# A change to a kernel

A Trainium2 kernel in raw Bass. Each change is traced through the code before it is run; then its result is given, and at the end why.

## The inputs

From the reference program:

~~~python
D_MODEL = 1024
BATCH = 1
SEQ = 2048
DEPTH = 1
CHUNK = 64
Q_BLOCK = 128
N_MEM = 256
EPS = 1e-6
ROPE_THETA = 500000.0
SB_HEADS = 8
SB_HEAD_DIM = D_MODEL // 16
SB_WIDTH = SB_HEADS * SB_HEAD_DIM
DF_HEADS = 4
DF_QK_DIM = D_MODEL // 32
DF_V_DIM = 2 * DF_QK_DIM
DF_WIDTH = DF_HEADS * DF_V_DIM
DF_ROT_DIMS = DF_QK_DIM // 4
MEM_HEADS = 4
MEM_HEAD_DIM = D_MODEL // 16
MEM_WIDTH = MEM_HEADS * MEM_HEAD_DIM
MIX_WIDTH = SB_WIDTH + DF_WIDTH + MEM_WIDTH
PROJ_SIZES = (SB_WIDTH, SB_WIDTH, SB_WIDTH, SB_WIDTH,
              2 * DF_HEADS * DF_QK_DIM, 2 * DF_HEADS * DF_QK_DIM,
              DF_WIDTH, DF_WIDTH,
              MEM_WIDTH, MEM_WIDTH)
PROJ_WIDTH = sum(PROJ_SIZES)
kernel_name = 'hymba_stickbreak_diffattn_memxattn_block'
_drawn_inputs = setup_inputs
def setup_inputs(seed: int = 0) -> dict:
    key = jax.random.key(seed)
    ks = jax.random.split(key, 12)
    f32 = jnp.float32
    x = jax.random.normal(ks[0], (BATCH, SEQ, D_MODEL), f32)
    mem = jax.random.normal(ks[1], (BATCH, N_MEM, D_MODEL), f32)
    offset = jax.random.randint(ks[2], (BATCH, 1), 0, 4096, dtype=jnp.int32)
    positions = (offset + jnp.arange(SEQ, dtype=jnp.int32)[None, :]).astype(jnp.int32)
    w_in = jax.random.normal(ks[3], (DEPTH, D_MODEL, PROJ_WIDTH), f32) * D_MODEL ** -0.5
    w_mem_kv = jax.random.normal(ks[4], (DEPTH, D_MODEL, 2 * MEM_WIDTH), f32) * D_MODEL ** -0.5
    w_out = jax.random.normal(ks[5], (DEPTH, MIX_WIDTH, D_MODEL), f32) * MIX_WIDTH ** -0.5
    g_pre = 1.0 + 0.02 * jax.random.normal(ks[6], (DEPTH, D_MODEL), f32)
    g_post = 1.0 + 0.02 * jax.random.normal(ks[7], (DEPTH, D_MODEL), f32)
    g_mem = 1.0 + 0.02 * jax.random.normal(ks[8], (DEPTH, D_MODEL), f32)
    g_subln = 1.0 + 0.02 * jax.random.normal(ks[9], (DEPTH, DF_V_DIM), f32)
    df_lambda = 0.1 * jax.random.normal(ks[10], (DEPTH, 4, DF_QK_DIM), f32)
    return {'x': x, 'mem': mem, 'positions': positions, 'w_in': w_in, 'w_mem_kv': w_mem_kv,
            'w_out': w_out, 'g_pre': g_pre, 'g_post': g_post, 'g_mem': g_mem,
            'g_subln': g_subln, 'df_lambda': df_lambda}
def setup_inputs(seed=0):
    import zlib
    import numpy as np
    out = dict(_drawn_inputs(seed))
    spreads = {}
    factors = {'g_post': 4.056, 'g_mem': 8.0, 'g_subln': 5.688, 'df_lambda': 4.744}
    for name, (base, spread) in spreads.items():
        noise = np.random.default_rng([zlib.crc32(name.encode()), seed]).standard_normal(out[name].shape)
        drawn = base * np.exp(spread * noise) if base else spread * noise
        out[name] = __import__('jax').numpy.asarray(drawn.astype(out[name].dtype))
    for name, factor in factors.items():
        out[name] = (out[name] * factor).astype(out[name].dtype)
    return out
~~~

## The kernel

This version passes the check below. Parts that the changes do not touch are left out, as marked.

~~~python
from contextlib import ExitStack
import math
import numpy as np
import concourse.bass as bass
from concourse import mybir
F32 = mybir.dt.float32
F32R = mybir.dt.float32r
BF16 = mybir.dt.bfloat16
I32 = mybir.dt.int32
ACT = mybir.ActivationFunctionType
ALU = mybir.AluOpType
AXX = mybir.AxisListType.X
P = 128
D = 1024
S = 2048
DC = D // P
SB = S // P
TQ = 512
NT = S // TQ
NMEM = 256
EPS = 1e-6
HD = 64
SB_H, DF_H, M_H = 8, 4, 4
DQ = 32
V_W = (SB_H + DF_H) * HD
WIDE, NARROW = 256, 128
N_V, N_G = V_W // WIDE, D // WIDE
C_SB = N_V + N_G
C_MK = C_SB + SB_H
C_X = C_MK + 4
NEG = -1e30
Z_MAX = 44.0
THETA = 500000.0
LAMBDA_INIT = 0.8 - 0.6 * math.exp(-0.3 * 0)
SB_STEPS = [(t, kb, max(0, kb - 4 * t)) for t in range(NT) for kb in range(4 * t + 4)]
N_ST = len(SB_STEPS)
SB_LAST = {t: max(i for i, s in enumerate(SB_STEPS) if s[0] == t) for t in range(NT)}
Z_BANK = (0, 1, 2, 3, 6)
SB_LEAD = 5
SB_PROJECT = ((0, 3, 14), (1, 0, 25), (1, 1, 32), (1, 2, 39))
SB_SPLIT = 18
SB_MULS = [i for i, s in enumerate(SB_STEPS) if s[1] > 0]
X_ITEMS = [(kind, k, n) for kind, k in (("m", 0), ("d", 0), ("d", 1), ("m", 1), ("d", 2), ("d", 3)) for n in range(NT)]
N_X = len(X_ITEMS) // NT
X_SLOT = (-1, -1, 0, 1, 3, 4, 5, 6, 7, 8, 9, 10, 12, 13, 14, 15, 17, 18, 19, 20, 22, 23, 24, 25)
X_BANK = (7, 5)
X_PAIRED = 6
X_AT = {s: [e for e in range(len(X_ITEMS)) if X_SLOT[e] == s] for s in range(-3, 40)}
X_D = [e for e, item in enumerate(X_ITEMS) if item[0] == "d"]
X_M = [e for e, item in enumerate(X_ITEMS) if item[0] == "m"]
X_SPLIT = {X_SLOT[NT * k + NT - 1]: k + 1 for k in range(N_X - 1)}
N_MT = (M_H // 2) * SB
N_SL = DF_H * SB // 2
UNITS = 6
GROUPS = (4, 4, 3, 3, 3)
GROUP_AT = tuple(sum(GROUPS[:g]) for g in range(len(GROUPS)))
N_GR = len(GROUPS)
PAIR = (SB + 1) * P
KEYS = 8 * P
def df_pair(s):
    k = s % (SB // 2)
    return s // (SB // 2), SB - 1 - k, k
def df_units(s):
    h, big, small = df_pair(s)
    return ([(big, first, first, keys, m) for m in range(2) for first, keys in ((0, KEYS), (KEYS, (big + 1) * P - KEYS))]
            + [(small, (big + 1) * P, 0, (small + 1) * P, m) for m in range(2)])
def df_blocks(s, g):
    h, big, small = df_pair(s)
    every = [(0, big, kb) for kb in range(big + 1)] + [(1, small, kb) for kb in range(small + 1)]
    return every[GROUP_AT[g]:GROUP_AT[g] + GROUPS[g]]
EVAC_ACT = (0, 2, 4)
def evacs(G, on_act):
    return sum((g % N_GR in EVAC_ACT) == on_act for g in range(G))
OUT_ROWS = [row for k in range(SB // 2) for row in (SB - 1 - k, k)]
WO_SLOT = {5 + 3 * k: k for k in range(DC)}
def build(nc, x, mem, positions, w_wide, w_narrow, w_out, g_pre, g_post, g_mem, g_subln,
          df_lambda, const_sq, const_col, out):
    ctx = ExitStack()
    with ctx:
        def sb(name, shape, dt, stack=ctx):
            return stack.enter_context(nc.sbuf_tensor(name, shape, dt))
        def sem(name):
            return ctx.enter_context(nc.semaphore(name))
        def dram(name, shape):
            return nc.dram_tensor(name, shape, F32, kind="Internal").ap()
        v_scr = dram("v_scr", (SB_H + DF_H, S, HD))
        gate_scr = dram("gate_scr", (S, D))
        y_scr = dram("y_scr", (S, D))
        rot_scr = dram("rot_scr", (2, P, S))
        qk_scr = dram("qk_scr", (DF_H, 2, P, S))
        ident = sb("ident", [P, P], F32)
# ... lines 92 to 101 left out
        with ExitStack() as a:
            p2 = sb("p2", [P, 2, PAIR], F32, a)
            at = sb("at", [P, 3, TQ], F32, a)
            osb = sb("osb", [P, 2, 4, HD], F32, a)
            osq = sb("osq", [P, 4, HD], F32, a)
# ... lines 107 to 113 left out
        ps = ctx.enter_context(nc.psum_tensor("ps", [P, 8, 512], F32))
# ... lines 115 to 128 left out
                sb_s = sb("sb_s", [P, S], F32R, a)
# ... lines 130 to 161 left out
        def w_hi(cols, dc):
            return w_hl[:, dc * cols:(dc + 1) * cols]
        def w_lo(cols, dc):
            return w_hl[:, (DC + dc) * cols:(DC + dc + 1) * cols]
        def raw(cols, dc):
            return w_raw[:, dc * cols:(dc + 1) * cols]
        spare = w_hl[:, 2 * DC * NARROW:].rearrange("p (a u n) -> p a u n", a=2, u=2)
        hi_tmp, lo_tmp = spare[:, 0], spare[:, 1]
        X_SUM, X_SRC = 4, 5
        psf = ps[:].rearrange("p b n -> p (b n)")
        def m_col(k, i):
            return small[:, 8 + 8 * k + 2 * (i % 4):10 + 8 * k + 2 * (i % 4)]
        def m_values(k):
            return ps[:, 2 * ((k + 1) % 2), NMEM:NMEM + 2 * HD]
        def df_ps(j):
            return psf[:, (j % 3) * KEYS:(j % 3 + 1) * KEYS]
        def df_stat(s, k, n=1):
            return small[:, 128 + 20 * (s % 3) + k:128 + 20 * (s % 3) + k + n]
        def df_rc(b):
            return small[:, 192 + 4 * (b % 3):196 + 4 * (b % 3)]
        def df_tmp(k, n):
            return small[:, 208 + k:208 + k + n]
        cos_sin = (w_raw[:, DC * NARROW:].rearrange("p (a n) -> p a n", a=2), cs_odd)
        def norm_col(k, t):
            return small[:, 8 + 8 * k + 2 * (t % 4):9 + 8 * k + 2 * (t % 4)]
        def col(k, u, n=1):
            return small[:, 8 + 8 * k + 4 * u:8 + 8 * k + 4 * u + n]
# ... lines 189 to 195 left out
        pos_in, trig_ch, trig_val, trig_out = sem("pos_in"), sem("trig_ch"), sem("trig_val"), sem("trig_out")
        sp_ps, sp_act, sp_dve = sem("sp_ps"), sem("sp_act"), sem("sp_dve")
        sb_z, sb_e, sb_ln, sb_sp, sb_hi, sb_lo, sb_cum, sb_w, sb_o, sb_acc, sb_ch = (
            sem("sb_" + n) for n in ("z", "e", "ln", "sp", "hi", "lo", "cum", "w", "o", "acc", "ch"))
# ... lines 200 to 231 left out
        def _(sp):
# ... lines 233 to 239 left out
            def load_x(t):
                if t >= 4:
                    sp.wait_ge(h_rows, t - 3)
                sp.dma_start(xb[:, t % 4, :], x[t * P:(t + 1) * P, :]).then_inc(x_in[t % 4], 16)
            def store_v(c, b):
                sp.wait_ge(vg_ok, 8 * c + 8 + b + 1)
                for r in range(2):
                    sp.dma_start(v_rows[4 * c:4 * c + 4, :, 2 * b + r, :].rearrange("h p d -> p h d"),
                                 ring[:, b % 2, r * WIDE:(r + 1) * WIDE].rearrange("p (h d) -> p h d", h=4)
                                 ).then_inc(vg_out[b % 2], 16)
# ... lines 250 to 271 left out
            def store_gates(c):
                for b in range(8):
                    sp.wait_ge(vg_ok, c * 8 + (N_V * 8 + 8 + b + 1))
                    for r in range(2):
                        s = (2 * b + r) * P
                        sp.dma_start(gate_scr[s:s + P, bass.ts(c, WIDE)],
                                     ring[:, b % 2, r * WIDE:(r + 1) * WIDE]).then_inc(vg_out[b % 2], 16)
            with sp.Fori(0, N_G - 1) as c:
                sp.wait_ge(w_lo_ok, c * DC + (N_V + 1) * DC)
                sp.dma_start(w_raw[:], w_wide[c + (N_V + 1)]).then_inc(w_raw_in, 16)
                store_gates(c)
            sp.wait_ge(w_lo_ok, C_SB * DC)
            sp.dma_start(w_raw_n, w_narrow[0]).then_inc(w_raw_in, 16)
            sp.wait_ge(trig_val, 2)
# ... lines 286 to 291 left out
            def load_v(h, first, end):
                sp.dma_start(v1[:, first:end, 0:HD], v_rows[h][:, first:end, :]).then_inc(sb_v[first > 0], 16)
            def stick(h, more):
                sp.wait_ge(w_lo_ok, h * DC + (C_SB + 1) * DC)
                sp.dma_start(w_raw_n, w_narrow[h + 1]).then_inc(w_raw_in, 16)
                for t in range(NT):
                    if t == NT - 1 and more:
                        sp.wait_ge(sb_o, h * N_ST + (1 + SB_STEPS.index((NT - 1, 4, 0))))
                        load_v(h + 1, 0, 4)
                        sp.wait_ge(sb_o, h * N_ST + (1 + N_ST))
                        load_v(h + 1, 4, SB)
                    sp.wait_ge(sb_acc, 1 + h * N_ST + (SB_LAST[t] + 1))
                    sp.dma_start(y_rows[t][:, :, bass.ts(h, HD)], acc[:, t % 2]).then_inc(sb_yout[t % 2], 16)
# ... lines 305 to 314 left out
            for c in range(C_MK, C_X + 1):
                sp.wait_ge(w_lo_ok, (c + 1) * DC)
                sp.dma_start(w_raw_n, w_narrow[c + 1 - C_SB]).then_inc(w_raw_in, 16)
            def load_cos_sin(f):
                if f >= 2:
                    sp.wait_ge(df_t1, f - 1)
                    sp.wait_ge(df_t2, f - 1)
                n = X_ITEMS[X_D[f]][2]
                for q in range(2):
                    sp.dma_start(cos_sin[f % 2][:, q, :], rot_scr[q, :, n * TQ:(n + 1) * TQ]).then_inc(df_cs[f % 2], 16)
            def store_qk(f):
                _, h, n = X_ITEMS[X_D[f]]
                cols = slice(n * TQ, (n + 1) * TQ)
                sp.wait_ge(df_hi, f + 1)
                sp.dma_start(qk_scr[h, 0, :, cols], hi_tmp[:, f % 2, :].bitcast(F32)).then_inc(qk_out[f % 2], 16)
                sp.wait_ge(df_lo, f + 1)
                sp.dma_start(qk_scr[h, 1, :, cols], lo_tmp[:, f % 2, :].bitcast(F32)).then_inc(qk_out[f % 2], 16)
            def load_qk(h):
                u, half = h % 2, S // 2
                for part, dst, row, first in ((0, df_k, 2 * DQ, 0), (0, df_q, 0, half), (1, df_k, 2 * DQ, half), (2, df_q, 0, 0)):
                    cols = slice(first, first + half)
                    for r, hl in enumerate((0, 1, 0) if dst is df_k else (0, 0, 1)):
                        sp.dma_start(dst[u][r * DQ:(r + 1) * DQ, :, cols].bitcast(F32),
                                     qk_scr[h, hl, row:row + 2 * DQ, cols].rearrange("(m p) s -> p m s", m=2)
                                     ).then_inc(df_in[u][part], 16)
            def load_df_v(h):
                dst = v2[:] if h % 2 else v1[:, :, 0:HD]
                sp.dma_start(dst, v_rows[h + SB_H]).then_inc(df_v[h % 2], 16)
            for f in range(2):
                load_cos_sin(f)
            for slot in range(N_MT + 4):
                if slot - 1 in X_SPLIT and X_SPLIT[slot - 1] + 1 < N_X:
                    k = X_SPLIT[slot - 1] + 1
                    sp.wait_ge(w_lo_ok, (C_X + k) * DC)
                    sp.dma_start(w_raw_n, w_narrow[C_X + k - C_SB]).then_inc(w_raw_in, 16)
                i = slot - 3
                if 0 <= i < N_MT:
# ... lines 352 to 361 left out
                if slot == X_SLOT[-1] + 3:
                    for u in range(2):
                        sp.wait_ge(qk_out[u], 32 * NT // 2)
                    sp.wait_ge(x_pj, len(X_ITEMS))
                    load_qk(0)
# ... lines 367 to 372 left out
            def load_wo(k):
                if k >= 2:
                    sp.wait_ge(wo_lo_ok, k - 1)
                sp.dma_start(w_raw[:, (k % 2) * D:(k % 2 + 1) * D], w_out[k * P:(k + 1) * P, :]).then_inc(wo_in[k % 2], 16)
            def load_y(i):
                row, first = OUT_ROWS[i], (DF_H - 1) * SB // 4
                if i == 0:
                    for q in range(2):
                        sp.wait_ge(sb_yout[q], 1 + 16 * SB_H * NT // 2)
                        sp.wait_ge(m_yout[q], 16 * N_MT // 2)
                    sp.wait_ge(df_yout[1], 64 * first // 2)
                    sp.wait_ge(df_z, (DF_H - 1) * 8 * UNITS)
                if i < 4:
                    sp.wait_ge(df_yout[0], 64 * (first // 2 + 1))
                sp.dma_start(gb[:, i % 4, :], gate_scr[row * P:(row + 1) * P, :]).then_inc(o_in[i % 4], 16)
                sp.dma_start(yb[:, i % 4, :], y_scr[row * P:(row + 1) * P, :]).then_inc(o_in[i % 4], 16)
# ... lines 389 to 414 left out
            def load_xr(i):
                if i >= 2:
                    sp.wait_ge(o_fin, i - 1)
                sp.dma_start(xr[:, i % 2, :], x[OUT_ROWS[i] * P:(OUT_ROWS[i] + 1) * P, :]).then_inc(o_xr[i % 2], 16)
            def store(i):
                sp.wait_ge(o_fin, i + 1)
                sp.dma_start(out[OUT_ROWS[i] * P:(OUT_ROWS[i] + 1) * P, :], ob[:, i % 2, :]).then_inc(o_out[i % 2], 16)
# ... lines 422 to 435 left out
        def _(pe):
            pe.wait_ge(const_ok, 6)
            def transposes(t):
                pe.wait_ge(h_rows, t + 1)
                for dc in range(DC):
                    if dc % 4 == 0 and t >= 2:
                        pe.wait_ge(ht_lo_ok, 2 * (t - 2) + dc // 4 + 1)
                    mm = pe.transpose(ps[:, 2 * (t % 2) + dc // 4, (dc % 4) * P:(dc % 4 + 1) * P],
                                      hb[:, t % 3, dc * P:(dc + 1) * P], ident[:])
                mm.then_inc(ht_ps, 1)
# ... lines 446 to 467 left out
            with pe.Fori(1, N_V + N_G) as c:
                for b in range(8):
# ... lines 470 to 481 left out
                    mm.then_inc(vg_ps, 1)
            def project(c, n, bank, done, part=None):
                for dc in range(DC) if part is None else range(2 * part, 2 * part + 2):
                    if n == 0:
                        pe.wait_ge(w_lo_ok, c * DC + (dc + 1))
                    cols = slice(n * TQ, (n + 1) * TQ)
                    pe.matmul(ps[:, bank, :], w_hi(NARROW, dc), ht_hi[:, dc, cols], start=(dc == 0), stop=False)
                    pe.matmul(ps[:, bank, :], w_hi(NARROW, dc), ht_lo[:, dc, cols], start=False, stop=False)
                    mm = pe.matmul(ps[:, bank, :], w_lo(NARROW, dc), ht_hi[:, dc, cols], start=False, stop=(dc == DC - 1))
                    if n == NT - 1 and dc < DC - 1:
                        mm.then_inc(w_free, 1)
                if part in (None, 3):
                    mm.then_inc(done, 1)
            def sb_scores(h, i):
                t, kb, j0 = SB_STEPS[i % N_ST]
                if kb == 0:
                    n = i // N_ST * NT + t + 1
                    pe.wait_ge(sp_act, h * 12 + 3 * n)
                    pe.wait_ge(sp_dve, h * 8 + 2 * n)
                if i >= 5:
                    pe.wait_ge(sb_w, h * N_ST + (i - 4))
                z = ps[:, Z_BANK[i % 5], j0 * P:TQ]
                cols = slice(t * TQ + j0 * P, (t + 1) * TQ)
                diag = kb >= 4 * t
                pe.matmul(z, sb_s[:, kb * P:(kb + 1) * P], sb_ma[:, cols], start=True, stop=False)
                mm = pe.matmul(z, sb_s[:, kb * P:(kb + 1) * P], sb_mb[:, cols], start=False, stop=True)
                if diag:
                    mm = pe.matmul(ps[:, Z_BANK[i % 5], j0 * P:(j0 + 1) * P], ident_b[:], sb_mask[:], start=False, stop=True,
                                   skip_group_check=True)
                mm.then_inc(sb_z, 1)
            def sb_sums(h, i):
                j0 = SB_STEPS[i % N_ST][2]
                pe.wait_ge(sb_lo, h * N_ST + (i + 1))
                for part in (sp_hi, ring_r):
                    mm = pe.matmul(ps[:, Z_BANK[i % 5], j0 * P:TQ], negtri[:], part[:, i % 4, j0 * P:TQ], start=False, stop=True,
                                   skip_group_check=True)
                mm.then_inc(sb_cum, 1)
            def sb_values(h, i):
                t, kb, j0 = SB_STEPS[i % N_ST]
                if i % N_ST == 0:
                    pe.wait_ge(sb_v[0], h * 16 + (16 * (i // N_ST) + 16))
                if i == SB_STEPS.index((1, 4, 0)):
                    pe.wait_ge(sb_v[1], h * 16 + 16)
                pe.wait_ge(sb_acc, 1 + h * N_ST + max(0, i - 1))
                pe.wait_ge(sb_w, h * N_ST + (i + 1))
                for j in range(j0, 4):
                    mm = pe.matmul(ps[:, 4 + i % 2, j * (HD + 1):(j + 1) * (HD + 1)], ring[:, 4 + i % 2, j * P:(j + 1) * P],
                                   v1[:, kb, :], start=True, stop=True)
                mm.then_inc(sb_o, 1)
            pe.wait_ge(vg_ok, 8 * (N_V + N_G + 1))
            def sb_slot(h, i, more):
                for ahead, n, at in SB_PROJECT:
                    if at <= i < at + 4 and (more or not ahead):
                        if i == at:
                            k = ahead * NT + n
                            pe.wait_ge(sp_act, h * 12 + 3 * k)
                            pe.wait_ge(sp_dve, h * 8 + 2 * k)
                        project(h + (C_SB + ahead), n, 7, sp_ps, i - at)
                if more or i < N_ST:
                    sb_scores(h, i)
                if 3 <= i and (more or i < N_ST + 3):
                    sb_sums(h, i - 3)
                if 4 <= i and (more or i < N_ST + 4):
                    sb_values(h, i - 4)
            for n in range(2):
                if n:
                    pe.wait_ge(sp_act, 3)
                    pe.wait_ge(sp_dve, 2)
                project(C_SB, n, 7, sp_ps)
            pe.wait_ge(sb_zero, 1)
            for i in range(SB_LEAD):
                if i == 0:
                    pe.wait_ge(sp_act, 6)
                    pe.wait_ge(sp_dve, 4)
                if i < 4:
                    project(C_SB, 2, 7, sp_ps, i)
                sb_slot(0, i, True)
            with pe.Fori(0, SB_H - 1) as h:
                for i in range(SB_LEAD, SB_LEAD + N_ST):
                    sb_slot(h, i, True)
            for i in range(SB_LEAD, SB_LEAD + N_ST):
                sb_slot(SB_H - 1, i, False)
            for b in range(2):
                pe.wait_ge(mm_h, b + 1)
                for dc in range(DC):
                    if dc % 4 == 0 and b == 1:
                        pe.wait_ge(mm_lo, dc // 4 + 1)
                    mm = pe.transpose(ps[:, dc // 4, (dc % 4) * P:(dc % 4 + 1) * P], mem_h[:, dc * P:(dc + 1) * P], ident[:])
                mm.then_inc(mm_ps, 1)
            pe.wait_ge(mm_lo, 4)
            for k in range(4):
                if k >= 2:
                    pe.wait_ge(mm_ka, k - 1)
                    pe.wait_ge(mm_kd, 2)
                for dc in range(DC):
                    pe.wait_ge(w_lo_ok, (C_MK + k) * DC + dc + 1)
                    for b in range(2 if k >= 2 else 1):
                        first, end = dc == 0, dc == DC - 1
                        if k < 2:
                            dst, rows = ps[:, 2 + k, 0:NMEM], slice(0, NMEM)
                            pe.matmul(dst, w_hi(NARROW, dc), mt_hi[:, dc, rows], start=first, stop=False)
                            pe.matmul(dst, w_hi(NARROW, dc), mt_lo[:, dc, rows], start=False, stop=False)
                            mm = pe.matmul(dst, w_lo(NARROW, dc), mt_hi[:, dc, rows], start=False, stop=end)
                        else:
                            dst, rows = ps[:, 2 * k + b, 0:P], slice(b * P, (b + 1) * P)
                            pe.matmul(dst, mt_hi[:, dc, rows], w_hi(NARROW, dc), start=first, stop=False)
                            pe.matmul(dst, mt_hi[:, dc, rows], w_lo(NARROW, dc), start=False, stop=False)
                            mm = pe.matmul(dst, mt_lo[:, dc, rows], w_hi(NARROW, dc), start=False, stop=end)
                    if dc < DC - 1:
                        mm.then_inc(w_free, 1)
                mm.then_inc(mm_kv, 1)
            def x_project(e):
                if e >= 2:
                    differential = sum(x <= e - 2 for x in X_D)
                    if e - 2 in X_D:
                        pe.wait_ge(df_x, differential)
                    else:
                        pe.wait_ge(m_qlo, e - 1 - differential)
                project(C_X + e // NT, X_ITEMS[e][2], X_BANK[e % 2], x_pj)
            def x_exchange(f):
                pe.wait_ge(df_t2, f)
                pe.wait_ge(df_x, f + 1)
                pe.matmul(ps[:, X_PAIRED, :], rotperm[:], ring[:, X_SRC, :], start=True, stop=True).then_inc(df_px, 1)
            pe.wait_ge(mm_kd, 2)
            pe.wait_ge(mm_ka, 4)
            for e in X_AT[-1]:
# ... lines 608 to 645 left out
            def df_scores(s, j):
# ... lines 647 to 650 left out
                U = s * UNITS + j
# ... lines 652 to 669 left out
            def wait_evac(G):
                if G % N_GR in EVAC_ACT:
                    pe.wait_ge(df_at_a, evacs(G + 1, True))
                else:
                    pe.wait_ge(df_at_d, evacs(G + 1, False))
            def df_turn(s, g):
                if not 0 <= s < N_SL:
                    return
                G = s * N_GR + g
# ... lines 679 to 689 left out
            def df_values(G):
# ... lines 691 to 699 left out
                for n, (r, row, kb) in enumerate(df_blocks(s, g)):
                    o0 = (2 * (s % 2) + r) * P
                    v = v2[:, kb, :] if h % 2 else v1[:, kb, 0:HD]
                    mm = pe.matmul(ps[0:HD, 7, o0:o0 + P], v, at[:, G % 3, n * P:(n + 1) * P], start=(kb == 0), stop=(kb == row))
                mm.then_inc(df_o, 1)
            def df_turn_back(s):
                if s % 2 or not 0 <= s < N_SL:
                    return
                b = s // 2
                pe.wait_ge(df_oc, b + 1)
                wait_evac((2 * b + 3) * N_GR - 1 if 2 * b + 3 <= N_SL else N_SL * N_GR - 1)
                for r4 in range(4):
                    mm = pe.transpose(ps[:, 6, r4 * HD:(r4 + 1) * HD], ots[:, r4 * P:(r4 + 1) * P], ident[0:HD, 0:HD])
                mm.then_inc(df_ot, 1)
# ... lines 714 to 731 left out
            def out_transposes(i):
                u = i % 2
                pe.wait_ge(o_yg, i + 1)
                for dc in range(DC):
                    if dc % 4 == 0 and i >= 2:
                        pe.wait_ge(o_tlo, 2 * (i - 2) + dc // 4 + 1)
                    mm = pe.transpose(ps[:, 2 * u + dc // 4, (dc % 4) * P:(dc % 4 + 1) * P],
                                      yb[:, i % 4, dc * P:(dc + 1) * P], ident[:])
                mm.then_inc(o_tps, 1)
            def out_products(i):
                u = i % 2
                pe.wait_ge(o_tlo, 2 * i + 2)
                for g in range(2):
                    if i >= 2:
                        pe.wait_ge(o_n, 2 * (i - 2) + g + 1)
                    dst, cols = ps[:, 4 + 2 * u + g, :], slice(g * 512, (g + 1) * 512)
                    for dc in range(DC):
                        pe.matmul(dst, yt_hi[:, u, dc, :], wo_hi[:, dc, cols], start=(dc == 0), stop=False)
                        pe.matmul(dst, yt_hi[:, u, dc, :], wo_lo[:, dc, cols], start=False, stop=False)
                        mm = pe.matmul(dst, yt_lo[:, u, dc, :], wo_hi[:, dc, cols], start=False, stop=(dc == DC - 1))
                    mm.then_inc(o_ps, 1)
# ... lines 753 to 761 left out
        def _(act):
            act.preload_act_table_set("natural_log_exp_and_others")
            def split_hi(c, cols, dc, free, whole=False):
                if dc == 0:
                    act.wait_ge(w_raw_in, c * 16 + 16)
                if free is not None:
                    done, value = free
                    if dc < DC - 1 and not whole:
                        act.wait_ge(w_free, c * (DC - 1) + (dc + 1 - (DC - 1)))
                    else:
                        act.wait_ge(done, value)
                nc.scalar.activation(w_hi(cols, dc), raw(cols, dc), ACT.Copy).then_inc(w_hi_ok, 1)
            def rsqrt_of(var, ln, y0, var_ok, n, ln_ok, y0_ok):
                act.wait_ge(var_ok, n)
                nc.scalar.activation(ln, var, ACT.Ln).then_inc(ln_ok, 1)
                act.wait_ge(ln_ok, n)
                nc.scalar.activation(y0, ln, ACT.Exp, scale=-0.5).then_inc(y0_ok, 1)
            def norm_square(t):
                act.wait_ge(x_in[t % 4], 16 * (t // 4) + 16)
                if t >= 3:
                    act.wait_ge(ht_ps, 1 + t - 2)
                nc.scalar.activation(hb[:, t % 3, :], xb[:, t % 4, :], ACT.Square, accum_out=norm_col(0, t)).then_inc(x_sq, 1)
            def norm_hi(t):
                act.wait_ge(ht_ps, 1 + t + 1)
                for g in range(2):
                    nc.scalar.activation(ht_hi[:, 4 * g:4 * g + 4, t * P:(t + 1) * P],
                                         ps[:, 2 * (t % 2) + g, :].rearrange("p (c s) -> p c s", c=4), ACT.Copy).then_inc(ht_hi_ok, 1)
            def values_out(c, b):
                act.wait_ge(vg_out[b % 2], 1 + 128 * c + 32 * (b // 2))
                act.wait_ge(vg_ps, 8 * c + b + 1)
                nc.scalar.activation(ring[:, b % 2, :], ps[:, b if c else 4 + b % 4, :], ACT.Copy).then_inc(vg_ok, 1)
# ... lines 793 to 808 left out
            def vg_last(c):
                return (vg_ps, c * 8)
# ... lines 811 to 824 left out
            def gates(c, cols):
                for b in range(8):
                    if b == 7:
                        for dc in range(DC):
                            split_hi(c + (N_V + 1), cols, dc, (vg_ps, c * 8 + (N_V * 8 + 8)), whole=cols == NARROW)
                    act.wait_ge(vg_ok, c * 8 + (N_V * 8 + 8 + b - 1))
                    act.wait_ge(vg_ps, c * 8 + (N_V * 8 + b + 1))
                    nc.scalar.activation(ring[:, 2 + b % 2, :], ps[:, b, :], ACT.Exp, scale=-1.0).then_inc(vg_e, 1)
            with act.Fori(0, N_G - 1) as c:
                gates(c, WIDE)
            gates(N_G - 1, NARROW)
            def sb_exp_z(h, i):
                j0 = SB_STEPS[i % N_ST][2]
                if i >= 4:
                    act.wait_ge(sb_cum, h * N_ST + (i - 3))
                act.wait_ge(sb_z, h * N_ST + (i + 1))
                nc.scalar.activation(ring[:, i % 4, j0 * P:], ps[:, Z_BANK[i % 5], j0 * P:], ACT.Exp).then_inc(sb_e, 1)
            def sb_log(h, i):
                j0 = SB_STEPS[i % N_ST][2]
                act.wait_ge(sb_e, h * N_ST + (i + 1))
                nc.scalar.activation(ring[:, i % 4, j0 * P:], ring[:, i % 4, j0 * P:], ACT.Ln, bias=1.0).then_inc(sb_ln, 1)
            def sb_exp_w(h, i):
                j0 = SB_STEPS[i % N_ST][2]
                if i >= 2:
                    act.wait_ge(sb_o, 1 + h * N_ST + (i - 1))
                act.wait_ge(sb_cum, h * N_ST + (i + 1))
                nc.scalar.activation(ring[:, 4 + i % 2, j0 * P:], ps[:, Z_BANK[i % 5], j0 * P:], ACT.Exp).then_inc(sb_w, 1)
            def sb_stack_hi(h, n, k):
                cols = slice(n % NT * TQ, (n % NT + 1) * TQ)
                act.wait_ge(sp_ps, h * NT + (n + 1))
                dst, src, scale = ((sb_ma[0:HD, cols], ps[0:HD, 7, :], HD ** -0.5), (sb_s[HD:P, cols], ps[HD:P, 7, :], 1.0),
                                   (sb_ma[HD:P, cols], ps[0:HD, 7, :], HD ** -0.5))[k]
                nc.scalar.activation(dst, src, ACT.Copy, scale=scale).then_inc(sp_act, 1)
            def sb_slot(h, i, more):
                if 1 <= i and (more or i <= N_ST):
                    sb_log(h, i - 1)
                if more or i < N_ST:
                    sb_exp_z(h, i)
                if 3 <= i and (more or i < N_ST + 3):
                    sb_exp_w(h, i - 3)
                for ahead, n, at in SB_PROJECT:
                    if at + 4 <= i < at + 6 and (more or not ahead):
                        for k in (0, 1) if i == at + 4 else (2,):
                            sb_stack_hi(h, ahead * NT + n, k)
                if SB_SPLIT <= i < SB_SPLIT + DC:
                    split_hi(h + (C_SB + 1), NARROW, i - SB_SPLIT, (sp_ps, h * NT + NT))
            act.wait_ge(trig_out, 32)
            for q in range(2):
                act.wait_ge(vg_out[q], 1 + 32 * 4 * (N_V + N_G))
            for n in range(2):
                for k in range(3):
                    sb_stack_hi(0, n, k)
            for i in range(SB_LEAD):
                sb_slot(0, i, True)
            for k in range(3):
                sb_stack_hi(0, 2, k)
            with act.Fori(0, SB_H - 1) as h:
                for i in range(SB_LEAD, SB_LEAD + N_ST):
                    sb_slot(h, i, True)
            for i in range(SB_LEAD, SB_LEAD + N_ST):
                sb_slot(SB_H - 1, i, False)
            for b in range(2):
                act.wait_ge(mm_in, 32 + 16 * b)
                if b:
                    act.wait_ge(mm_ps, 1)
                nc.scalar.activation(mem_h, mem_x, ACT.Square, accum_out=col(0, b)).then_inc(mm_sq, 1)
                rsqrt_of(col(1, b), col(2, b), col(3, b), mm_ch, 5 * b + 1, mm_ln, mm_y0) if b == 0 else None
                if b:
                    act.wait_ge(mm_ch, 6)
                    nc.scalar.activation(col(2, 1), col(1, 1), ACT.Ln).then_inc(mm_ln, 1)
                    act.wait_ge(mm_ln, 2)
                    nc.scalar.activation(col(3, 1), col(2, 1), ACT.Exp, scale=-0.5).then_inc(mm_y0, 1)
                act.wait_ge(mm_ps, b + 1)
                for g in range(2):
                    nc.scalar.activation(mt_hi[:, 4 * g:4 * g + 4, b * P:(b + 1) * P],
                                         ps[:, g, :].rearrange("p (c s) -> p c s", c=4), ACT.Copy).then_inc(mm_hi, 1)
            for k in range(4):
                for dc in range(DC):
                    split_hi(C_MK + k + 1, NARROW, dc, (mm_kv, k + 1))
                act.wait_ge(mm_kv, k + 1)
                if k < 2:
                    nc.scalar.activation(km_hi[:, k, :], ps[:, 2 + k, 0:NMEM], ACT.Copy).then_inc(mm_ka, 1)
                else:
                    nc.scalar.activation(vm[:, :, (k - 2) * P:(k - 1) * P], ps[:, 2 * k:2 * k + 2, 0:P], ACT.Copy).then_inc(mm_ka, 1)
            def x_move(e):
                kind, k, n = X_ITEMS[e]
                act.wait_ge(x_pj, e + 1)
                if kind == "m":
                    if k:
                        act.wait_ge(m_s, 4 * n + 4)
                    nc.scalar.activation(qm_hi[:, n * TQ:(n + 1) * TQ], ps[:, X_BANK[e % 2], :], ACT.Copy, scale=HD ** -0.5).then_inc(m_qhi, 1)
                    return
                f = X_D.index(e)
                if f == 0:
                    act.wait_ge(df_scale, 2)
                if f:
                    act.wait_ge(df_x2, f)
                nc.scalar.activation(ring[:, X_SRC, :], ps[:, X_BANK[e % 2], :], ACT.Copy, scale=qk_scale[:]).then_inc(df_x, 1)
            def x_hi(f):
                act.wait_ge(df_x2, f + 1)
                if f >= 2:
                    act.wait_ge(qk_out[f % 2], 32 * (f // 2))
                nc.scalar.activation(hi_tmp[:, f % 2, :], ring[:, X_SUM, :], ACT.Copy).then_inc(df_hi, 1)
            for e in X_AT[-1]:
                x_move(e)
            for i in range(N_MT + 3):
# ... lines 931 to 946 left out
                if i in X_SPLIT:
                    for dc in range(DC):
                        split_hi(C_X + X_SPLIT[i], NARROW, dc, (x_pj, NT * X_SPLIT[i]))
                for e in X_AT[i]:
                    x_move(e)
# ... lines 952 to 967 left out
            def df_weigh(s, part):
                if not 0 <= s < N_SL:
                    return
                h, big, small = df_pair(s)
                first, end = ((0, KEYS), (KEYS, (big + 1) * P), ((big + 1) * P, PAIR))[part]
                act.wait_ge(df_kap, s + 1)
                x = p2[:, s % 2, first:end]
                nc.scalar.activation(x, x, ACT.Copy, scale=df_stat(s, (18, 18, 19)[part])).then_inc(df_p2s, 1)
            def df_evac(s, g):
                if not 0 <= s < N_SL:
                    return
                G = s * N_GR + g
                w = GROUPS[g] * P
                act.wait_ge(df_t, G + 1)
                if G >= 3:
                    act.wait_ge(df_o, G - 2)
                nc.scalar.activation(at[:, G % 3, 0:w], ps[:, 6, 0:w], ACT.Copy).then_inc(df_at_a, 1)
            def df_take(s):
                if s % 2 or not 0 <= s < N_SL:
                    return
                b = s // 2
                act.wait_ge(df_o, 2 * N_GR * (b + 1))
                if b:
                    act.wait_ge(df_ot, b)
                nc.scalar.activation(ots[:], ps[0:HD, 7, :], ACT.Copy).then_inc(df_oc, 1)
            def df_square(s):
                if s % 2 or not 0 <= s < N_SL:
                    return
                b = s // 2
                act.wait_ge(df_ob, b + 1)
                if b:
                    act.wait_ge(df_ss, b)
                nc.scalar.activation(osq[:], osb[:, b % 2], ACT.Square).then_inc(df_sq, 1)
            def df_root(s):
                if s % 2 or not 0 <= s < N_SL:
                    return
                rsqrt_of(df_tmp(4, 4), df_tmp(8, 4), df_tmp(12, 4), df_var, s // 2 + 1, df_ln, df_y0)
# ... lines 1005 to 1027 left out
            def out_hi(i):
                u = i % 2
                act.wait_ge(o_tps, i + 1)
                if i >= 2:
                    act.wait_ge(o_ps, 2 * (i - 2) + 2)
                for g in range(2):
                    nc.scalar.activation(yt_hi[:, u, 4 * g:4 * g + 4, :],
                                         ps[:, 2 * u + g, :].rearrange("p (c s) -> p c s", c=4), ACT.Copy).then_inc(o_thi, 1)
            def out_square(i):
                u = i % 2
                if i >= 2:
                    act.wait_ge(o_out[u], 16 * (i // 2))
                    act.wait_ge(o_fin, i - 1)
                for g in range(2):
                    act.wait_ge(o_ps, 2 * i + g + 1)
                    nc.scalar.activation(ob[:, u, g * 512:(g + 1) * 512], ps[:, 4 + 2 * u + g, :], ACT.Square,
                                         accum_out=col(g, u)).then_inc(o_sq, 1)
                rsqrt_of(col(2, u), col(3, u), col(4, u), o_var, i + 1, o_ln, o_y0)
# ... lines 1046 to 1052 left out
        def _(dve):
            def split_lo(c, cols, dc):
                dve.wait_ge(w_hi_ok, c * DC + (dc + 1))
                nc.vector.tensor_tensor(w_lo(cols, dc), raw(cols, dc), w_hi(cols, dc).bitcast(F32), ALU.subtract).then_inc(w_lo_ok, 1)
            def newton(var, y0, tmp, y, chain, n):
                nc.vector.tensor_tensor(tmp, y0, y0, ALU.mult).then_inc(chain, 1)
                dve.wait_ge(chain, n + 1)
                nc.vector.tensor_tensor(tmp, tmp, var, ALU.mult).then_inc(chain, 1)
                dve.wait_ge(chain, n + 2)
                nc.vector.tensor_scalar(tmp, tmp, -0.5, 1.5, ALU.mult, ALU.add).then_inc(chain, 1)
                dve.wait_ge(chain, n + 3)
                nc.vector.tensor_tensor(y, tmp, y0, ALU.mult).then_inc(chain, 1)
                dve.wait_ge(chain, n + 4)
# ... lines 1066 to 1078 left out
            def norm_var(t):
                dve.wait_ge(x_sq, t + 1)
                nc.vector.tensor_scalar(norm_col(1, t), norm_col(0, t), 1.0 / D, EPS, ALU.mult, ALU.add).then_inc(x_var, 1)
            def norm_rows(t):
                dve.wait_ge(x_y0, t + 1)
                newton(norm_col(1, t), norm_col(3, t), norm_col(4, t), norm_col(5, t), x_nr, t * 4)
                nc.vector.scalar_tensor_tensor(out=hb[:, t % 3, :], in0=xb[:, t % 4, :], scalar=norm_col(5, t), in1=gpre_b[:],
                                               op0=ALU.mult, op1=ALU.mult).then_inc(h_rows, 1)
            def norm_lo(t):
                for g in range(2):
                    dve.wait_ge(ht_hi_ok, t * 2 + (g + 1))
                    rows = (slice(None), slice(4 * g, 4 * g + 4), slice(t * P, (t + 1) * P))
                    nc.vector.tensor_tensor(ht_lo[rows], ps[:, 2 * (t % 2) + g, :].rearrange("p (c s) -> p c s", c=4),
                                            ht_hi[rows].bitcast(F32), ALU.subtract).then_inc(ht_lo_ok, 1)
# ... lines 1093 to 1141 left out
                    e = ring[:, 2 + b % 2, :]
                    dve.wait_ge(vg_e, c * 8 + (b + 1))
                    nc.vector.tensor_scalar(e, e, 1.0, None, ALU.add).then_inc(vg_ch, 1)
                    dve.wait_ge(vg_ch, c * 16 + (2 * b + 1))
                    nc.vector.reciprocal(e, e).then_inc(vg_ch, 1)
                    dve.wait_ge(vg_out[b % 2], 1 + c * 128 + (128 * N_V + 32 * (b // 2)))
                    dve.wait_ge(vg_ch, c * 16 + (2 * b + 2))
                    nc.vector.tensor_tensor(ring[:, b % 2, :], ps[:, b, :], e, ALU.mult).then_inc(vg_ok, 1)
            with dve.Fori(0, N_G - 1) as c:
                gates(c, WIDE)
            gates(N_G - 1, NARROW)
            def sb_softplus(h, i):
                j0 = SB_STEPS[i % N_ST][2]
                dve.wait_ge(sb_ln, h * N_ST + (i + 1))
                sp_ = ring[:, i % 4, j0 * P:]
                nc.vector.scalar_tensor_tensor(out=sp_, in0=sp_, scalar=Z_MAX, in1=ps[:, Z_BANK[i % 5], j0 * P:],
                                               op0=ALU.min, op1=ALU.max).then_inc(sb_sp, 1)
                dve.wait_ge(sb_sp, h * N_ST + (i + 1))
                nc.vector.tensor_copy(sp_hi[:, i % 4, j0 * P:], sp_).then_inc(sb_hi, 1)
            def sb_add(h, i):
                t, kb, j0 = SB_STEPS[i]
                o = ps[:, 4 + i % 2, 0:4 * (HD + 1)].rearrange("p (j d) -> p j d", j=4)[:, j0:, :]
                a = acc[:, t % 2, j0:, :]
                dve.wait_ge(sb_o, 1 + h * N_ST + (i + 1))
                if kb == 0:
                    dve.wait_ge(sb_yout[t % 2], 1 + h * 32 + (16 if t >= 2 else 0))
                    nc.vector.tensor_copy(a, o[:, :, 0:HD]).then_inc(sb_acc, 1)
                    return
                dve.wait_ge(sb_acc, 1 + h * N_ST + i)
                nc.vector.scalar_tensor_tensor(out=a, in0=o[:, :, HD:HD + 1].broadcast_to((P, 4 - j0, HD)), scalar=-1.0, in1=a,
                                               op0=ALU.add, op1=ALU.mult).then_inc(sb_ch, 1)
                dve.wait_ge(sb_ch, h * len(SB_MULS) + (5 + SB_MULS.index(i)))
                nc.vector.tensor_tensor(a, o[:, :, 0:HD], a, ALU.subtract).then_inc(sb_acc, 1)
            def sb_stack_lo(h, n, k):
                cols = slice(n % NT * TQ, (n % NT + 1) * TQ)
                dve.wait_ge(sp_act, h * 12 + (3 * n + 3))
                if k == 0:
                    nc.vector.scalar_tensor_tensor(out=sb_mb[HD:P, cols], in0=ps[0:HD, 7, :], scalar=HD ** -0.5,
                                                   in1=sb_ma[0:HD, cols].bitcast(F32), op0=ALU.mult, op1=ALU.subtract).then_inc(sp_dve, 1)
                if k == 1:
                    nc.vector.tensor_tensor(sb_s[0:HD, cols], ps[HD:P, 7, :], sb_s[HD:P, cols].bitcast(F32),
                                            ALU.subtract).then_inc(sp_dve, 1)
            def sb_slot(h, i, more):
                if i >= 5:
                    sb_add(h, i - 5)
                if 1 <= i and (more or i <= N_ST):
                    sb_softplus(h, i - 1)
                for ahead, n, at in SB_PROJECT:
                    if at + 5 <= i < at + 7 and (more or not ahead):
                        sb_stack_lo(h, ahead * NT + n, i - at - 5)
                    if i == at + 5 == SB_LEAD + N_ST - 1 and more:
                        sb_stack_lo(h, ahead * NT + n, 1)
                if SB_SPLIT < i <= SB_SPLIT + DC:
                    split_lo(h + (C_SB + 1), NARROW, i - SB_SPLIT - 1)
            dve.wait_ge(trig_out, 32)
            nc.vector.memset(sb_mb[0:HD, :].bitcast(F32), 0.0).then_inc(sb_zero, 1)
            for n in range(2):
                for k in range(2):
                    sb_stack_lo(0, n, k)
            for i in range(SB_LEAD):
                sb_slot(0, i, True)
            for k in range(2):
                sb_stack_lo(0, 2, k)
            with dve.Fori(0, SB_H - 1) as h:
                for i in range(SB_LEAD, SB_LEAD + N_ST):
                    sb_slot(h, i, True)
            for i in range(SB_LEAD, SB_LEAD + N_ST):
                sb_slot(SB_H - 1, i, False)
            for b in range(2):
                dve.wait_ge(mm_sq, b + 1)
                nc.vector.tensor_scalar(col(1, b), col(0, b), 1.0 / D, EPS, ALU.mult, ALU.add).then_inc(mm_ch, 1)
                dve.wait_ge(mm_y0, b + 1)
                newton(col(1, b), col(3, b), col(4, b), col(5, b), mm_ch, 5 * b + 1)
                nc.vector.scalar_tensor_tensor(out=mem_h, in0=mem_x, scalar=col(5, b), in1=mem_g,
                                               op0=ALU.mult, op1=ALU.mult).then_inc(mm_h, 1)
                for g in range(2):
                    dve.wait_ge(mm_hi, 2 * b + g + 1)
                    rows = (slice(None), slice(4 * g, 4 * g + 4), slice(b * P, (b + 1) * P))
                    nc.vector.tensor_tensor(mt_lo[rows], ps[:, g, :].rearrange("p (c s) -> p c s", c=4),
                                            mt_hi[rows].bitcast(F32), ALU.subtract).then_inc(mm_lo, 1)
            for k in range(4):
                for dc in range(DC):
                    split_lo(C_MK + k + 1, NARROW, dc)
                if k < 2:
                    dve.wait_ge(mm_ka, k + 1)
                    nc.vector.tensor_tensor(km_lo[:, k, :], ps[:, 2 + k, 0:NMEM], km_hi[:, k, :].bitcast(F32), ALU.subtract).then_inc(mm_kd, 1)
            def x_lo(e):
                _, k, n = X_ITEMS[e]
                g = k * NT + n
                cols = slice(n * TQ, (n + 1) * TQ)
                dve.wait_ge(m_qhi, g + 1)
                nc.vector.scalar_tensor_tensor(out=qm_lo[:, cols], in0=ps[:, X_BANK[e % 2], :], scalar=HD ** -0.5,
                                               in1=qm_hi[:, cols].bitcast(F32), op0=ALU.mult, op1=ALU.subtract).then_inc(m_qlo, 1)
            def x_cosine(f):
                dve.wait_ge(df_x, f + 1)
                dve.wait_ge(df_cs[f % 2], 32 * (f // 2 + 1))
                if f:
                    dve.wait_ge(df_hi, f)
                    dve.wait_ge(df_lo, f)
                nc.vector.tensor_tensor(ring[:, X_SUM, :], ring[:, X_SRC, :], cos_sin[f % 2][:, 0, :], ALU.mult).then_inc(df_t1, 1)
            def x_rotate(f):
                dve.wait_ge(df_px, f + 1)
                dve.wait_ge(df_t1, f + 1)
                nc.vector.tensor_tensor(ring[:, X_SRC, :], ps[:, X_PAIRED, :], cos_sin[f % 2][:, 1, :], ALU.mult).then_inc(df_t2, 1)
                dve.wait_ge(df_t2, f + 1)
                nc.vector.tensor_tensor(ring[:, X_SUM, :], ring[:, X_SUM, :], ring[:, X_SRC, :], ALU.add).then_inc(df_x2, 1)
            for e in X_AT[-1]:
                x_lo(e)
            for i in range(N_MT + 3):
                if i < N_MT:
                    dve.wait_ge(m_s, i + 1)
                    nc.vector.tensor_reduce(m_col(0, i), ps[:, 2 * (i % 2):2 * (i % 2) + 2, 0:NMEM], AXX, ALU.max).then_inc(m_mx, 1)
                    dve.wait_ge(m_mx, i + 1)
# ... lines 1255 to 1277 left out
            def df_min(s, j):
                if s >= N_SL:
                    return
                row, _, first, keys, m = df_units(s)[j]
                if s >= 3 and j == 0:
                    dve.wait_ge(df_p2s, 3 * (s - 2))
                dve.wait_ge(df_z, s * UNITS + j + 1)
                least = nc.vector.tensor_reduce(df_stat(s, (0, 2, 0, 2, 6, 6)[j] + m), df_ps(j)[:, 0:keys], AXX, ALU.min)
                least.then_inc(df_mn if j >= 4 else df_b, 1)
                if j in (1, 3):
                    dve.wait_ge(df_b, 4 * s + j + 1)
                    nc.vector.tensor_tensor(df_stat(s, 4 + m), df_stat(s, m), df_stat(s, 2 + m), ALU.min).then_inc(df_mn, 1)
# ... lines 1290 to 1304 left out
            def df_evac(s, g):
                if not 0 <= s < N_SL:
                    return
                G = s * N_GR + g
                w = GROUPS[g] * P
                dve.wait_ge(df_t, G + 1)
                if G >= 3:
                    dve.wait_ge(df_o, G - 2)
                nc.vector.tensor_copy(at[:, G % 3, 0:w], ps[:, 6, 0:w]).then_inc(df_at_d, 1)
            def df_rows(s):
                if s % 2 or not 0 <= s < N_SL:
                    return
                b = s // 2
                dve.wait_ge(df_ot, b + 1)
                if b >= 2:
                    dve.wait_ge(df_sq, b - 1)
                nc.vector.tensor_copy(osb[:, b % 2], ps[:, 6, 0:4 * HD].rearrange("p (j d) -> p j d", j=4)).then_inc(df_ob, 1)
# ... lines 1322 to 1372 left out
            def out_gate(i):
                dve.wait_ge(o_in[i % 4], 32 * (i // 4 + 1))
                nc.vector.tensor_tensor(yb[:, i % 4, :], yb[:, i % 4, :], gb[:, i % 4, :], ALU.mult).then_inc(o_yg, 1)
            def out_lo(i):
                u = i % 2
                for g in range(2):
                    dve.wait_ge(o_thi, 2 * i + g + 1)
                    nc.vector.tensor_tensor(yt_lo[:, u, 4 * g:4 * g + 4, :], ps[:, 2 * u + g, :].rearrange("p (c s) -> p c s", c=4),
                                            yt_hi[:, u, 4 * g:4 * g + 4, :].bitcast(F32), ALU.subtract).then_inc(o_tlo, 1)
# ... lines 1382 to 1435 left out
def kernel(x, mem, positions, w_in, w_mem_kv, w_out, g_pre, g_post, g_mem, g_subln, df_lambda):
    import concourse.bacc as bacc
    from concourse.bass_utils import run_bass_kernel_spmd
    def tiled(cols):
        return np.ascontiguousarray(cols.reshape(DC, P, -1).transpose(1, 0, 2).reshape(P, -1))
    w = np.asarray(w_in)[0]
    names = ("sb_q", "sb_k", "sb_v", "sb_g", "df_q", "df_k", "df_v", "df_g", "m_q", "m_g")
    sizes = (512, 512, 512, 512, 256, 256, 256, 256, 256, 256)
    part, at = {}, 0
    for name, n in zip(names, sizes):
        part[name] = w[:, at:at + n]
        at += n
    wide = np.concatenate([part[n] for n in ("sb_v", "df_v", "sb_g", "df_g", "m_g")], axis=1)
    wide = np.stack([tiled(wide[:, c * WIDE:(c + 1) * WIDE]) for c in range(N_V + N_G)])
    kv = np.asarray(w_mem_kv)[0]
    def head(q, k, h):
        return np.concatenate([part[q][:, h * HD:(h + 1) * HD], part[k][:, h * HD:(h + 1) * HD]], axis=1)
# ... lines 1453 to 1481 left out
    args = [nc.dram_tensor(n, a.shape, mybir.dt.from_np(a.dtype), kind="ExternalInput").ap() for n, a in arrays.items()]
    args.append(nc.dram_tensor("out_y", (S, D), F32, kind="ExternalOutput").ap())
# ... lines 1484 to 1487 left out
~~~

## The check

Each version is built for the chip and then run in the instruction-level simulator with its race detector on. The run must end, and the outputs must be finite and agree with the reference within bounds. A version can fail by a data race, a semaphore race, a deadlock, NaN or inf, wrong values, a read of memory that it has not written, or a refusal by the build. The simulator fills memory that was never written with NaN and refuses most reads of bytes that still belong to an earlier tile.

## Change 1, to the kernel above

~~~diff
--- before.py
+++ after.py
@@ -37,8 +37,8 @@
 SB_LAST = {t: max(i for i, s in enumerate(SB_STEPS) if s[0] == t) for t in range(NT)}
 Z_BANK = (0, 1, 2, 3, 6)
 SB_LEAD = 5
-SB_PROJECT = ((0, 3, 14), (1, 0, 25), (1, 1, 32), (1, 2, 39))
-SB_SPLIT = 18
+SB_PROJECT = ((0, 3, 10), (1, 0, 19), (1, 1, 28), (1, 2, 37))
+SB_SPLIT = 12
 SB_MULS = [i for i, s in enumerate(SB_STEPS) if s[1] > 0]
 X_ITEMS = [(kind, k, n) for kind, k in (("m", 0), ("d", 0), ("d", 1), ("m", 1), ("d", 2), ("d", 3)) for n in range(NT)]
 N_X = len(X_ITEMS) // NT
~~~

### Trace

1. The diff has one hunk with two constants.
   - `SB_PROJECT` goes from slots 14/25/32/39 to 10/19/28/37. It moves `project` into PSUM bank 7, `sb_stack_hi` (ACT) and `sb_stack_lo` (DVE). Buffers: `sb_ma`, `sb_mb`, `sb_s`. Semaphores: `sp_ps`, `sp_act`, `sp_dve`, `w_free`.
   - `SB_SPLIT` goes from 18 to 12. It moves `split_hi`/`split_lo` on `w_hl`, with `w_hi_ok` and `w_lo_ok`.

2. Step layout: t=0 has steps 0-3, t=1 4-11, t=2 12-23, t=3 24-39, so N_ST=40. Loop slots run 5 to 44; slots 40-44 carry steps 0-4 of the next head. Step 24+kb reads `sb_s[:, kb*P:(kb+1)*P]`, so K block group n=0 is read by t=3 at slots 24-27, group 1 at 28-31, group 2 at 32-35 and group 3 at 36-39.

3. Entry (0,3,10). PE projects at slots 10-13. At slot 10 it waits `sp_act` >= 12h+9 and `sp_dve` >= 8h+6, which are group 2's moves. For h=0 these come from the prologue; for later heads, from slots 41-43 of the head before. ACT moves at slots 14 and 15, DVE at 15 and 16. The first reader is step 24, which waits `sp_act` >= 12h+12 and `sp_dve` >= 8h+8. The columns' old readers, steps 24-39 of the head before, were passed through `sb_z` much earlier. This entry closes.

4. Split. At slot 12+dc ACT waits `w_free` >= 7(C_SB+h)+dc+1. PE gives that count at slot 10+dc//2, and for dc=7 `sp_ps` reaches 4h+4 at slot 13. DVE's `split_lo` runs at slots 13-20. Could entry (1,0,19) starve? Its dc=0,1 at slot 19 need DVE slots 13,14; dc=6,7 at slot 22 need slots 19,20. Each wait points to an earlier slot, so there is no cycle. The raw load comes from `stick(h)`, behind the earlier head's last `sb_acc` at DVE slot 44, ahead of slot 12 of this head. The split closes.

5. Entry (1,2,37). PE uses slots 37-40, ACT 41 and 42, DVE 42 and 43. The special line `i == at + 5 == SB_LEAD + N_ST - 1` was true for at=39 (44) and is now never true (42 for the last entry). Is a move lost? The plain test `at + 5 <= i < at + 7` covers 42 and 43, both inside the loop, so k=0 and k=1 each run once. Counts per head remain 12 and 8. Group 2's old readers (32-35) precede ACT slot 41. Closed.

6. Entry (1,1,28). ACT first writes at slot 32, after `sb_exp_z` of step 32 waited `sb_z` >= 40h+33. The Trainium skill states that matmuls complete in program order, so steps 28-31 have been read. DVE follows at 33 and 34 through `sp_act`. Closed.

7. Entry (1,0,19). PE finishes at slot 22 and raises `sp_ps` to 4h+5. ACT slot 23 runs `sb_stack_hi(h, 4, 0)` and `(h, 4, 1)`. With n=4, `cols` is 0:512 and k=1 writes `sb_s[HD:P, 0:512]`, the next head's K high part. Have steps 24-27 read the old K by then? ACT's latest PE evidence at slot 23 is `sb_z` >= 40h+24 (step 23), `sb_cum` for step 20 and `sp_ps` >= 4h+5. None covers step 24. The old slot was 29, where `sb_z` covered step 29.

8. Does PE wait in the other direction? Step 24 waits `sp_act` >= 12h+12, which is group 3's count, and `sb_w` >= 40h+20. ACT's `sb_exp_w` for step 20 precedes its slot-23 stacking, and step 19's precedes that. So `pe.matmul(z, sb_s[:, kb * P:(kb + 1) * P], ...)` with kb=0 at step 24 is unordered against ACT's write of the same partitions 64-127, columns 0:128. Step 25 waits only for `sb_w` of step 20, so kb=1 is unordered too.

9. Step 26 waits `sb_w` >= 40h+22, which ACT gives at slot 24, after issuing the k=1 write. Steps 26 and 27 thus meet the next head's keys in those rows, and DVE's k=1 write of `sb_s[0:HD]` at slot 25 also overlaps the later readers. Scores of rows 1536-2047 against keys 256-511 would be wrong as well, but those values are compared only at the end.

10. On PE, `sb_ma` columns 0:512 are read only by t=0, steps 0-3, so their early rewrite is harmless. The damage is confined to `sb_s`.

11. Ranking: the missing order between ACT's overwrite of `sb_s` group 0 and PE's steps 24-25 exists already in head 0, since `more` is true there. It is met before any output comparison. Wrong values stand behind it. No deadlock was found. The forecast is a data race.

Verdict before the run: it fails with a data race (chance of passing: 3 in 100).

### Result

The version failed with a data race.

~~~text
RaceCondition: Single-core race (core 0)
WRITE(sb_s) without proper synchronization with prior op READ(sb_s) which is PE instruction #3108, but this WRITE is only synchronized with PE instructions through #3102.
Prior Instruction I-2399 :  PE Matmult out=[dt.float32@ps_set+3072:[[4096, 128], [1, 512]]] in=[dt.float32r@sb_mb_set+1536:[[2048, 128], [1, 512]], dt.float32r@sb_s_set:[[2048, 128], [1, 128]]] start_tensor_calc=False stop_tensor_calc=True tile_size=(128, 128) tile_position=(0, 0)  update:S[sb_z]++1
Current Instruction I-8834 : ACT Activation wait:S[sp_ps]>=R[Activation_tmp_8829] out=[dt.float32r@sb_s_set+131072:[[2048, 64], [1, 512]]] in=[dt.float32@ps_set+265728:[[4096, 64], [1, 512]], 0, 1, 0] func=ActivationFunctionType.Copy  update:S[sp_act]++1
~~~

## Trying a fix

Steps 7 and 8 found it: I-8834 is ACT's `sb_s[HD:P, cols]` copy, ordered only through PE #3102, while I-2399 (#3108) still reads `sb_s`. Slot 27's `sb_z` wait first covers step 27, so entry (1,0) needs 23; seven-slot spacing then puts (1,1) at 30.

~~~diff
--- before.py
+++ after.py
@@ -38,5 +38,5 @@
 Z_BANK = (0, 1, 2, 3, 6)
 SB_LEAD = 5
-SB_PROJECT = ((0, 3, 10), (1, 0, 19), (1, 1, 28), (1, 2, 37))
+SB_PROJECT = ((0, 3, 10), (1, 0, 23), (1, 1, 30), (1, 2, 37))
 SB_SPLIT = 12
 SB_MULS = [i for i, s in enumerate(SB_STEPS) if s[1] > 0]
~~~

At slot 27 `sb_exp_z` waits for step 27 before ACT overwrites group 0; DVE follows through `sp_act`. Leaving (1,1) at 28 would deadlock: PE would wait for DVE's slot-29 move, which sits behind step 28's softplus. At 30 that move needs only earlier PE slots. Entry (1,2) finishes on DVE at 43, and counts stay 12 and 8 per head. The split remains early; its left-out neighbours are the small remaining risk. Chance of passing: 94 in 100.

The patched version passed the check.

The pass confirms that the patch removes the race and brings in no deadlock; the version was not run on a chip. It is a cure: ACT and DVE overwrite the old keys after step 27's read. `(1, 0)` gives up four of its six slots and `(1, 1)` two of its four; `(0, 3, 10)`, `(1, 2, 37)` and `SB_SPLIT = 12` stay. No other group shows the slip. Keeping 28, or trying 29, was not run.

## Why change 1 failed

The Trainium skill's architecture overview gives the rule: engines are independent, and unsynced access to the same memory is a hazard. Before the change, ACT's slot 29 held the stacking behind a `sb_z` wait that covered every old reader. A chip would be harmed: step 26 waits for a `sb_w` that ACT gives after the overwrite, so it likely reads the next head's keys (not run).

The trace in hindsight. Step 7 decided it: ACT's evidence at slot 23 ends at step 23. Step 8 rightly showed that the opposite direction has no wait either. Both hold on a recount.

The failing run settles the step-24 race. Step 9's wrong scores, a later consequence of the same fault, were not reached. The patched version does not have them, since its group 0 stacking starts at slot 27. Its pass also bears out steps 3, 4 and 5 for the entries kept at 10 and 37 and the split at 12, though with the two middle entries later than the trace had them. No deciding step rested on left-out lines.

To carry over. When a software-pipelined refill of a single-buffered operand is moved earlier, find the last step that reads the old contents and check that some wait which the writer has passed by its new slot, directly or through another engine, covers that step.
